# A change to a kernel

A Trainium2 kernel in Tile. Each change is traced through the code before it is run; then its result is given, and at the end why.

## The inputs

From the reference program:

~~~python
D_MODEL = 1024
BATCH = 1
SEQ = 512
DEPTH = 1
CHUNK = 64
EPS = 1e-6
D_MIX = D_MODEL
D_A = D_MIX // 2
A_HEADS = 4
A_HEAD_DIM = D_A // A_HEADS
GMLP_BLOCK = 128
D_B = D_MIX - D_A
B_HEADS = 4
B_KEY_DIM = D_B // B_HEADS
B_VAL_DIM = D_B // B_HEADS
D_BK = B_HEADS * B_KEY_DIM
D_BV = B_HEADS * B_VAL_DIM
D_IN = 2 * D_A + 2 * D_BK + 2 * D_BV
N_GROUPS = 4
EXPERTS_PER_GROUP = 8
N_EXPERTS = N_GROUPS * EXPERTS_PER_GROUP
TOP_K_IN_GROUP = 2
D_EXPERT = D_MODEL // 2
MOE_BLOCK = 256
DEPTH_2 = 2
N_MIXERS = 4
CONV_WIDTH = 3
CONV_DIM = D_MODEL
DIL_WINDOWS = (128, 512, 2048)
DIL_RATES = (1, 4, 16)
DIL_HEADS = 8
DIL_HEAD_DIM = D_MODEL // DIL_HEADS
DIL_DIM = DIL_HEADS * DIL_HEAD_DIM
SWA_HALF = 128
SWA_Q_HEADS = 16
SWA_KV_HEADS = 4
SWA_HEAD_DIM = 64
SWA_DIM = SWA_Q_HEADS * SWA_HEAD_DIM
DIFF_HEADS = 8
DIFF_HEAD_DIM = D_MODEL // (2 * DIFF_HEADS)
DIFF_DIM = DIFF_HEADS * 2 * DIFF_HEAD_DIM
Q_BLOCK = 128
ROPE_THETA = 10000.0
NORM_EPS = 1e-6
SUBLN_EPS = 1e-5
def setup_inputs(seed=0):
    out = dict(first_inputs(seed))
    for name, value in second_inputs(seed + 1).items():
        if name != "x":
            out[name + "_2"] = value
    return out
def setup_inputs(seed=0):
    import zlib
    import numpy as np
    out = dict(_drawn_inputs(seed))
    spreads = {}
    factors = {'gmlp_v_gain': 2.936,
     'hgrn_lower_bounds': 4.022,
     'b_group_router': 6.424,
     'b_expert_router': 3.454,
     'norm_g_2': 5.666,
     'final_g_2': 2.822}
    for name, (base, spread) in spreads.items():
        noise = np.random.default_rng([zlib.crc32(name.encode()), seed]).standard_normal(out[name].shape)
        drawn = base * np.exp(spread * noise) if base else spread * noise
        out[name] = __import__('jax').numpy.asarray(drawn.astype(out[name].dtype))
    for name, factor in factors.items():
        out[name] = (out[name] * factor).astype(out[name].dtype)
    return out
~~~

## The kernel

This version passes the check below. Parts that the changes do not touch are left out, as marked.

~~~python
from collections import deque
from functools import partial
from contextlib import ExitStack
import concourse.bass as bass
import concourse.tile as tile
from concourse import mybir
from concourse._compat import with_exitstack
F32 = mybir.dt.float32
F32R = mybir.dt.float32r
BF = mybir.dt.bfloat16
I32 = mybir.dt.int32
AF = mybir.ActivationFunctionType
OP = mybir.AluOpType
AX = mybir.AxisListType
PSUM = bass.MemoryType.PSUM
S, D = 512, 1024
KT = D // 128
NT = S // 128
NE, NG, EPG = 32, 4, 8
CAP = 64
NEXTRA = 8
NPAIR = NE // 2
HEADS = 8
EPS = 1e-6
BIG = 1.0e6
NEG = -1.0e30
SLOTS = 21
# ... lines 28 to 36 left out
):
    nc = tc.nc
    V, A, P, T = nc.vector, nc.scalar, nc.gpsimd, nc.tensor
    dbg = dbg or {}
    cp = ctx.enter_context(tc.tile_pool(name="const", bufs=1))
    wp = ctx.enter_context(tc.tile_pool(name="big", bufs=SLOTS))
    sp = ctx.enter_context(tc.tile_pool(name="small", bufs=2))
    pp = ctx.enter_context(tc.tile_pool(name="psum", bufs=8, space=PSUM))
    ctx.enter_context(tc.manual_schedule())
    live = [0]
    def W(shape, dt=F32, name="w"):
        live[0] += 1
        return wp.tile(shape, dt, tag="w", name=name)
    def free(*ts):
        live[0] -= len(ts)
    def bank(shape=(128, 512), name="ps"):
        return pp.tile(list(shape), F32, tag="b", name=name)
    def mm(o, l, r, start, stop):
        T.matmul(o, l, r, start=start, stop=stop)
    specs = []
    loaded, parts, wlive = {}, {}, [0]
    at = {"load": 0, "split": 0, "taken": 0, "reserve": 2, "ahead": 2, "depth": 2, "most": SLOTS}
    def want(src, shape, cut=True):
        specs.append((src, shape, cut))
        return len(specs) - 1
    def emit_load():
        j = at["load"]
        src, shape, _ = specs[j]
        loaded[j] = W(shape, name="ld")
        wlive[0] += 0 if specs[j][2] else 1
        nc.sync.dma_start(loaded[j], src)
        at["load"] = j + 1
    def emit_split(cuts=1):
        j = at["split"]
        while at["load"] <= j:
            emit_load()
        _, shape, cut = specs[j]
        at["split"] = j + 1
        if cut:
            raw = loaded.pop(j)
            hi = W(shape, F32R, name="hi")
            lo = W(shape, F32R, name="lo")
            parts[j] = (hi, lo)
            n = shape[1] // cuts
            for a in range(cuts):
                r = slice(a * n, (a + 1) * n)
                A.activation(hi[:, r], raw[:, r], AF.Copy)
                V.tensor_tensor(lo[:, r], raw[:, r], hi[:, r].bitcast(F32), op=OP.subtract)
                if a == cuts - 1:
                    free(raw)
                yield
    def pump():
        while (at["load"] < len(specs) and at["load"] - at["split"] < at["depth"]
               and live[0] < SLOTS - at["reserve"] and wlive[0] < at["most"]):
            emit_load()
    def presplit():
        j = at["split"]
        if j < at["load"] and j < at["taken"] + at["ahead"] and live[0] < SLOTS - 1 and specs[j][2]:
            for _ in emit_split():
                pass
    def get(j):
        while at["split"] <= j:
            for _ in emit_split():
                pass
        at["taken"] = j + 1
        return parts.pop(j) if specs[j][2] else loaded.pop(j)
    side, back = deque(), deque()
    def step(queue):
        while queue:
            try:
                next(queue[0])
                return
            except StopIteration:
                queue.popleft()
    def drain(queue=side):
        while queue:
            step(queue)
    def feat_spec(src, c0):
        return want(src[:, c0:c0 + 256].rearrange("(k p) f -> p k f", p=128), [128, 8, 256])
    def tok_spec(src, c0, order=(0, 1)):
        return [want(src[a * 512:(a + 1) * 512, c0:c0 + 512].rearrange("(k p) f -> p k f", p=128),
                     [128, 4, 512]) for a in order]
    xr = x[0].rearrange("(t p) d -> p t d", p=128)
    h = cp.tile([128, NT, D], F32, name="h")
# ... lines 121 to 129 left out
    for t in range(NT):
        nc.sync.dma_start(h[:, t, :], xr[:, t, :])
        if t == 0:
            nc.sync.dma_start(g1[:, 0, :], norm1_gain[0:1, :].to_broadcast([128, D]))
            emit_load()
    ident = cp.tile([128, 128], F32, name="ident")
    ones = cp.tile([128, 128], F32, name="ones")
    jp = cp.tile([128, 128], F32, name="jp")
    P.iota(jp, pattern=[[1, 128]], base=0, channel_multiplier=-1, allow_small_or_imprecise_dtypes=True)
    V.tensor_scalar(ident, jp, 0.0, None, op0=OP.is_equal)
    mhalf = cp.tile([128, 8], F32, name="mhalf")
    V.memset(mhalf, -0.5)
    def rstd(out, ss, n, eps, w):
        P.tensor_scalar(out, ss, 1.0 / n, eps, op0=OP.mult, op1=OP.add)
        P.tensor_tensor(out, out, mhalf[:, :w], op=OP.pow)
    class Split:
        def __init__(self):
            self.t = {}
        def quad(self, a):
            if a not in self.t:
                self.t[a] = [W([128, 4, 512], F32R, name=n) for n in ("ah", "al")]
            return self.t[a]
        def __getitem__(self, k):
            hi, lo = self.quad(k // 4)
            return hi[:, k % 4, :], lo[:, k % 4, :]
        def free(self):
            for t in self.t.values():
                free(*t)
    def sumsq(t, src, out, junk):
        if t % 4 == 2:
            V.scalar_tensor_tensor(junk[:, 1, :], src, 1.0, src, op0=OP.mult, op1=OP.mult, accum_out=out)
        else:
            A.activation(junk[:, 0, :], src, AF.Square, accum_out=out)
    def turn_split(dst, half, t, src):
        pt = bank()
        c = slice(t * 128, (t + 1) * 128)
        for k in range(4):
            T.transpose(pt[:, k * 128:(k + 1) * 128], src[:, k * 128:(k + 1) * 128], ident)
        p3 = pt.rearrange("p (k s) -> p k s", k=4)
        hi, lo = dst.quad(half)
        A.activation(hi[:, :, c], p3, AF.Copy)
        V.tensor_tensor(lo[:, :, c], p3, hi[:, :, c].bitcast(F32), op=OP.subtract)
    LB, NB2, BS, NGC, BM, CK, CC = 0, 8, 16, 20, 36, 84, 108
    NROW = 116
    rows = cp.tile([NROW, 128], F32, name="rows")
    cols = cp.tile([128, NROW], F32, name="cols")
    ph = ExitStack()
    hp_ = ph.enter_context(tc.tile_pool(name="phase1", bufs=1))
    smask = hp_.tile([128, 512], F32, name="smask")
    cm_f = hp_.tile([128, 128], F32, name="cm_f")
    cmask = hp_.tile([128, 128], I32, name="cmask")
    sv = hp_.tile([128, 4, 2, 4], F32, name="sv")
    so = hp_.tile([128, 4, 4, 2], F32, name="so")
    dec = hp_.tile([128, 4, 8], F32, name="dec")
    lbt = hp_.tile([128, 6, 4], F32, name="lbt")
    lb, oml = lbt[:, 0, :], lbt[:, 1, :]
    RUN = 6
    def run_group(ps, terms, first=True, last=True):
        terms = list(terms)
        for n, (l, r) in enumerate(terms):
            mm(ps, l, r, first and n == 0, last and n == len(terms) - 1)
            if n % RUN == RUN - 1:
                yield
    def passes(pairs):
        for lh, ll, rh, rl in pairs:
            yield lh, rh
            yield lh, rl
            yield ll, rh
    def feat_job(j, act, evac, m0):
        hi, lo = get(j)
        for m in range(2):
            ps = bank()
            c = slice(m * 128, (m + 1) * 128)
            yield from run_group(ps, passes(
                (hi[:, k, c], lo[:, k, c], *act[k]) for k in range(KT)))
            evac(m0 + m, ps)
        free(hi, lo)
    def half_pass(ps, w, act, t, a, first, last):
        c = slice(t * 128, (t + 1) * 128)
        return run_group(ps, passes(
            (act[4 * a + k][0][:, c], act[4 * a + k][1][:, c], w[0][:, k, :], w[1][:, k, :])
            for k in range(4)), first, last)
    def tok_job(js, act, evac, order=(0, 1)):
        ps = {}
        for n, a in enumerate(order):
            w = get(js[n])
            for t in range(NT):
                if n == 0:
                    ps[t] = bank()
                yield from half_pass(ps[t], w, act, t, a, n == 0, n == 1)
                if n == 1:
                    evac(t, ps[t])
            free(*w)
    def tile_job(js, act, evac, order=(0, 1)):
        wts = [get(j) for j in js]
        for t in range(NT):
            ps = bank()
            for n, a in enumerate(order):
                yield from half_pass(ps, wts[n], act, t, a, n == 0, n == 1)
            evac(t, ps)
        free(*[b for w in wts for b in w])
    def drive(gen, every=2, back_every=2):
        n = 0
        for _ in gen:
            n += 1
            pump()
            presplit()
            if n % every == 0:
                step(side)
            if n % back_every == 0:
                step(back)
    mods = {}
    def mod_task(l, eng):
        acc = W([128, 2, D], name="acc")
        m = cp.tile([128, 24], F32, name=f"mod{l}")
        wms = deque()
        todo = [(part, n) for part in range(3) for n in range(4)]
        def load(part, n):
            wm = W([128, 2, D], name="wm")
            eng.dma_start(wm, w_mod_2[l, n * 256:(n + 1) * 256, part * D:(part + 1) * D]
                          .rearrange("(k p) f -> p k f", p=128))
            wms.append(wm)
        load(*todo[0])
        for i, (part, n) in enumerate(todo):
            if i + 1 < len(todo):
                load(*todo[i + 1])
            yield
            wm = wms.popleft()
            dst = acc[:, part % 2, :]
            for k in range(2):
                s = cs[:, 2 * n + k:2 * n + k + 1]
                if n + k == 0:
                    V.tensor_scalar(dst, wm[:, k, :], s, None, op0=OP.mult)
                else:
                    V.scalar_tensor_tensor(dst, wm[:, k, :], s, dst, op0=OP.mult, op1=OP.add)
                yield
            free(wm)
            if n == 3:
                for _ in range(3):
                    yield
                pc = bank()
                for j in range(8):
                    mm(pc[:, j:j + 1], dst[:, j * 128:(j + 1) * 128], ones[:, 0:1], True, True)
                b = BM + 24 * l + 8 * part
                V.tensor_tensor(m[:, 8 * part:8 * part + 8], pc[:, :8], cols[:, b:b + 8], op=OP.add)
                yield
        V.scalar_tensor_tensor(m[:, 8:16], m[:, 8:16], 1.0, cols[:, NGC + 8 * l:NGC + 8 * l + 8],
# ... lines 277 to 280 left out
    def gate_rows(l, gb):
        for a in range(2):
            pt = bank()
            for k in range(4):
                T.transpose(pt[:, k * 128:(k + 1) * 128], mods[l][2][:, 4 * a + k:4 * a + k + 1].to_broadcast([128, 128]), ident)
            A.activation(gb[:, a * 512:(a + 1) * 512], pt, AF.Copy)
    cs = cp.tile([128, 8], F32, name="cs")
    xs = [W([128, 2, D], name="xs") for _ in range(2)]
    junk = W([128, 2, D], name="junk")
    ss1 = cp.tile([128, 8], F32, name="ss1")
    nT = Split()
    def norm1(t):
        x_t = xs[t // 2][:, t % 2, :]
        sumsq(t, h[:, t, :], ss1[:, t:t + 1], junk)
        rstd(ss1[:, 4 + t:5 + t], ss1[:, t:t + 1], D, EPS, 1)
        V.scalar_tensor_tensor(x_t, h[:, t, :], ss1[:, 4 + t:5 + t], g1[:, 0, :], op0=OP.mult, op1=OP.mult)
    def turn1(t):
        for half in range(2):
            turn_split(nT, half, t, xs[t // 2][:, t % 2, half * 512:(half + 1) * 512])
# ... lines 300 to 310 left out
    wsT = rowg[:, 3, :].rearrange("p (g j) -> p g j", g=4)
    nc.sync.dma_start(rowg[:, 0, :], gmlp_v_gain[0:1, :].to_broadcast([128, 512]))
    nc.sync.dma_start(rowg[:, 1, :], hgrn_out_gain[0:1, :].to_broadcast([128, 512]))
    nc.sync.dma_start(ws, gmlp_w_s[0].rearrange("g i j -> i g j"))
    pump()
    norm1(0)
    turn1(0)
# ... lines 318 to 332 left out
        pc = bank()
# ... lines 334 to 337 left out
        V.tensor_scalar(cm_f, jp, 0.0, None, op0=OP.is_ge)
# ... lines 339 to 358 left out
    IV = W([128, 4, 512], name="iv")
    def ev_i(t, ps):
        A.activation(IV[:, t, :], ps, AF.Copy)
# ... lines 362 to 364 left out
    HA, HB = {}, {}
    HO = W([128, 4, 512], name="ho")
    def ev_f(m, ps):
        F, K = HA[m // 2][:, m % 2, :], HA[m // 2][:, 2 + m % 2, :]
        A.activation(F, ps, AF.Sigmoid)
        V.tensor_scalar(F, F, oml[:, m:m + 1], lb[:, m:m + 1], op0=OP.mult, op1=OP.add)
        V.tensor_scalar(K, F, -1.0, 1.0, op0=OP.mult, op1=OP.add)
    def ev_q(m, ps):
        Q = HB[m // 2][:, m % 2, :]
        A.activation(Q, ps, AF.Sigmoid)
        V.tensor_tensor(Q, ps, Q, op=OP.mult)
    def ch(ap):
        return ap.rearrange("p (c s) -> p c s", s=64)
    hgrn_done = []
    def hgrn(a):
# ... lines 380 to 405 left out
        SC, KDT = ([hd[:, i + l, :] for l in range(2)] for i in (0, 2))
        ST = W([128, 2, 8, 128], name="st")
# ... lines 408 to 439 left out
        for l in range(2):
# ... lines 441 to 444 left out
            for n4 in range(4):
                c = slice(n4 * 128, (n4 + 1) * 128)
                if n4:
                    mm(po[:, c], SC[l][:, c], IV[:, n4, e], True, False)
                else:
                    for b in range(2):
                        mm(po[64 * b:64 * b + 64, c], SC[l][:, b * 64:(b + 1) * 64], IV[:, n4, e], True, b == 0)
                for n in range(max(2 * n4, 1), 2 * n4 + 2):
                    b = n % 2
                    mm(po[64 * b:64 * b + 64, c], B[l][:, n * 64:(n + 1) * 64], st[:, n, :], False, True)
            po3 = po.rearrange("p (t e) -> p t e", e=128)
            sq = sp.tile([128, 512], F32, name="sq", tag="sq")
            A.activation(sq, po, AF.Square)
            V.tensor_reduce(so[:, m, :, 0], sq.rearrange("p (t e) -> p t e", e=128), axis=AX.X, op=OP.add)
            rstd(so[:, m, :, 1], so[:, m, :, 0], 128, EPS, 4)
            V.tensor_tensor(HO[:, :, e], po3, so[:, m, :, 1:2].to_broadcast([128, 4, 128]), op=OP.mult)
            yield
        free(hb, hd, ST)
# ... lines 463 to 469 left out
    GV = W([128, 4, 512], name="gv")
    def ev_v(t, ps):
        gv = GV[:, t, :]
        A.activation(gv, ps, AF.Gelu)
        sq = sp.tile([128, 512], F32, name="sq", tag="sq")
        A.activation(sq, gv, AF.Square)
        V.tensor_reduce(sv[:, t, 0, :], sq.rearrange("p (g e) -> p g e", e=128), axis=AX.X, op=OP.add)
        rstd(sv[:, t, 1, :], sv[:, t, 0, :], 128, EPS, 4)
        g3 = gv.rearrange("p (g e) -> p g e", e=128)
        V.tensor_tensor(g3, g3, sv[:, t, 1, :, None].to_broadcast([128, 4, 128]), op=OP.mult)
        V.tensor_tensor(gv, gv, rowg[:, 0, :], op=OP.mult)
    drive(tok_job(j_v, nT, ev_v), every=1)
    MX = W([128, 4, 512], name="mx")
    def gmlp_mix():
        for n in range(4):
            pm = bank()
            for g in range(4):
                c = slice(g * 128, (g + 1) * 128)
                mm(pm[:, c], wsT[:, g, :], GV[:, n, c], True, True)
            V.tensor_tensor(MX[:, n, :].rearrange("p (g e) -> p g e", e=128),
                            pm.rearrange("p (g e) -> p g e", e=128),
                            cols[:, BS:BS + 4, None].to_broadcast([128, 4, 128]), op=OP.add)
            yield
        free(GV)
    side.append(gmlp_mix())
    cT = Split()
    def ev_g(t, ps):
        while len(hgrn_done) < 2:
            step(side)
        sg = sp.tile([128, 512], F32, name="sg", tag="sg")
        A.activation(sg, ps, AF.Sigmoid)
        V.tensor_tensor(sg, sg, ps, op=OP.mult)
        V.tensor_tensor(sg, sg, rowg[:, 1, :], op=OP.mult)
        V.tensor_tensor(HO[:, t, :], HO[:, t, :], sg, op=OP.mult)
    drive(tok_job(j_g, nT, ev_g))
    free(IV)
    def cat_b():
        yield
        yield
        for t in range(NT):
            turn_split(cT, 1, t, HO[:, t, :])
            yield
        free(HO)
    side.append(cat_b())
    def cat_a(t):
        yield
        turn_split(cT, 0, t, MX[:, t, :])
        yield
    def ev_u(t, ps):
        gu = sp.tile([128, 512], F32, name="gu", tag="sg")
        A.activation(gu, ps, AF.Gelu)
        V.tensor_tensor(MX[:, t, :], MX[:, t, :], gu, op=OP.mult)
        side.append(cat_a(t))
    drive(tok_job(j_u, nT, ev_u), every=1)
    nT.free()
    free(rowg)
    jg, ju, jd = {}, {}, {}
    for p in range(NPAIR):
        for d, w in ((jg, w_gate), (ju, w_up)):
            for a in range(2):
                for e in (2 * p, 2 * p + 1):
                    d[e, a] = want(w[0, e, a * 512:(a + 1) * 512, :].rearrange("(k q) f -> q k f", q=128),
                                   [128, 4, 512], False)
        for a in range(2):
            for e in (2 * p, 2 * p + 1):
                jd[e, a] = want(w_down[0, e, :, a * 512:(a + 1) * 512].rearrange("(k q) f -> q k f", q=128),
                                [128, 4, 512], False)
    def moe_get(j):
        at["split"] = at["taken"] = j + 1
        while at["load"] <= j:
            emit_load()
        return loaded.pop(j)
    ph.close()
    ph = ExitStack()
    rp = ph.enter_context(tc.tile_pool(name="phase2", bufs=1))
    def small(shape, name, dt=F32):
        return rp.tile(shape, dt, name=name)
    wr = small([128, KT, NG + NE], "wr", F32)
    rbias = small([128, NG + NE], "rbias", F32)
    io32 = small([128, NT, NE], "io32", F32)
    P.iota(io32, pattern=[[0, NT], [1, NE]], base=0, channel_multiplier=0, allow_small_or_imprecise_dtypes=True)
    io100 = small([128, NT, NE], "io100", F32)
    V.tensor_scalar(io100, io32, -100.0, None, op0=OP.add)
    io256 = small([128, 256], "io256", F32)
    P.iota(io256, pattern=[[1, 256]], base=0, channel_multiplier=0, allow_small_or_imprecise_dtypes=True)
    pcol = small([128, NPAIR + NEXTRA], "pcol", F32)
    P.iota(pcol, pattern=[[128, NPAIR + NEXTRA]], base=0, channel_multiplier=1, allow_small_or_imprecise_dtypes=True)
    ones_b = small([128, 128], "ones_b", BF)
    V.tensor_copy(ones_b, ones)
    tri_b = small([128, 128], "tri_b", BF)
    V.tensor_scalar(tri_b, jp, 0.0, None, op0=OP.is_gt)
    P.dma_start(wr[:, :, 0:NG], w_group_router[0].rearrange("(k p) g -> p k g", p=128))
    P.dma_start(wr[:, :, NG:], w_expert_router[0].rearrange("(k p) g -> p k g", p=128))
    P.dma_start(rbias[:, 0:NG], b_group_router[0:1, :].to_broadcast([128, NG]))
    P.dma_start(rbias[:, NG:], b_expert_router[0:1, :].to_broadcast([128, NE]))
    n2c = cols[:, NB2:NB2 + 8]
    V.tensor_tensor(wr, wr, n2c[:, :, None].to_broadcast([128, KT, NG + NE]), op=OP.mult)
    hH = [W([128, 2, D], F32R, name="hH") for _ in range(2)]
    hL = [W([128, 2, D], F32R, name="hL") for _ in range(2)]
    ss2 = small([128, 3, NT], "ss2")
    lg = small([128, NT, NG + NE], "lg")
    def route_half(t, a):
        c = slice(a * 512, (a + 1) * 512)
        sq = sp.tile([128, 512], F32, name="sq", tag="sq")
# ... lines 574 to 577 left out
        nr = sp.tile([128, 4, 128], F32, name="nr", tag="sg")
# ... lines 579 to 587 left out
        if a == 0:
            V.tensor_copy(lg[:, t, :], pl[:, :NG + NE])
        else:
            V.tensor_tensor(lg[:, t, :], lg[:, t, :], pl[:, :NG + NE], op=OP.add)
            V.scalar_tensor_tensor(lg[:, t, :], lg[:, t, :], r, rbias, op0=OP.mult, op1=OP.add)
            split_in(t)
        yield
    def split_in(t):
        r = ss2[:, 2, t:t + 1]
        H = hH[t // 2][:, t % 2, :]
        A.activation(H, h[:, t, :], AF.Copy, scale=r)
        V.scalar_tensor_tensor(hL[t // 2][:, t % 2, :], h[:, t, :], r, H.bitcast(F32), op0=OP.mult, op1=OP.subtract)
    def ev_o(a):
        def ev(t, ps):
            c = slice(a * 512, (a + 1) * 512)
            V.tensor_tensor(h[:, t, c], h[:, t, c], ps, op=OP.add)
            side.append(route_half(t, a))
        return ev
    at["depth"], at["reserve"], at["most"] = 30, 4, 8
    drive(tok_job(j_o[0], cT, ev_o(0), (1, 0)), every=1)
    drain(back)
    free(MX)
    at["reserve"] = 2
    drive(tile_job(j_o[1], cT, ev_o(1), (1, 0)), every=1)
    cT.free()
    if "h1" in dbg:
        nc.sync.dma_start(dbg["h1"].rearrange("(t p) d -> p t d", p=128), h)
    at["reserve"], at["most"] = 0, 14
    pump()
    drain()
    def bc(ap, shape):
        return ap.to_broadcast(shape)
    gl = lg[:, :, 0:NG]
    el = lg[:, :, NG:]
# ... lines 622 to 627 left out
    mb = small([128, NT, NE], "mb", BF)
    def first_max(src, n, io, m, idx, oh, tmp):
        V.tensor_reduce(m, src, axis=AX.X, op=OP.max)
        V.tensor_tensor(tmp, src, bc(m[:, :, None], [128, NT, n]), op=OP.is_equal)
        V.scalar_tensor_tensor(tmp, tmp, -100.0, io, op0=OP.mult, op1=OP.add)
        V.tensor_reduce(idx, tmp, axis=AX.X, op=OP.min)
        V.tensor_tensor(oh, io100, bc(idx[:, :, None], [128, NT, n]), op=OP.is_equal) if n == NE else \
            V.tensor_tensor(oh, io100[:, :, :NG], bc(idx[:, :, None], [128, NT, n]), op=OP.is_equal)
    first_max(gl, NG, io32[:, :, :NG], gm, gi, ga, gb)
    V.tensor_tensor(gb, gl, bc(gm[:, :, None], [128, NT, NG]), op=OP.subtract)
    A.activation(gb, gb, AF.Exp)
    V.tensor_scalar(ga, ga, -NEG, NEG, op0=OP.mult, op1=OP.add)
# ... lines 640 to 646 left out
    V.tensor_tensor(mb, on1[0], on1[1], op=OP.add)
    pr = bank()
    for t in range(NT):
        c = slice(t * NE, (t + 1) * NE)
        for u in range(t + 1):
            mm(pr[:, c], ones_b if u < t else tri_b, mb[:, u, :], u == 0, u == t)
    c = slice(NT * NE, (NT + 1) * NE)
    for u in range(NT):
        mm(pr[:, c], ones_b, mb[:, u, :], u == 0, u == NT - 1)
    rk = small([128, 2, NT], "rk")
    cnt = small([128, NE], "cnt")
    for c in range(2):
        V.tensor_tensor(eb, pr[:, :NT * NE].rearrange("p (t e) -> p t e", e=NE), on1[c], op=OP.mult)
        V.tensor_reduce(rk[:, c, :], eb, axis=AX.X, op=OP.add)
    V.tensor_copy(cnt, pr[:, NT * NE:(NT + 1) * NE])
    sl, ov = small([128, 2, NT], "sl"), small([128, 2, NT], "ov")
    V.tensor_scalar(sl, ii, float(CAP), 100.0 * CAP, op0=OP.mult, op1=OP.add)
    V.tensor_tensor(sl, sl, rk, op=OP.add)
    V.tensor_scalar(ov, rk, float(CAP), BIG, op0=OP.is_ge, op1=OP.mult)
    V.tensor_tensor(sl, sl, ov, op=OP.add)
    V.tensor_reduce(gs, gb, axis=AX.X, op=OP.add)
    V.tensor_tensor(tq, mx[:, 1, :], mx[:, 0, :], op=OP.subtract)
    A.activation(w2, tq, AF.Exp)
    V.tensor_scalar(w1, w2, 1.0, None, op0=OP.add)
    V.tensor_tensor(w1, w1, gs, op=OP.mult)
    V.reciprocal(w1, w1)
    V.tensor_tensor(w2, w2, w1, op=OP.mult)
    RW = W([128, 4, 512], name="RW")
    def rows_of(n, src):
        pt = bank()
        for t in range(NT):
            T.transpose(pt[:, t * 128:(t + 1) * 128], bc(src[:, t:t + 1], [128, 128]), ident)
        if n % 2:
            A.activation(RW[:, n, :], pt, AF.Copy)
        else:
            V.tensor_copy(RW[:, n, :], pt)
    for n, src in enumerate((sl[:, 0, :], sl[:, 1, :], w1, w2)):
        rows_of(n, src)
    at["reserve"], at["most"] = 0, 12
    pump()
    XT, OT, OHT = {}, {}, {}
    wsl = small([128, 2, NPAIR + NEXTRA], "wsl")
    s256 = small([128, 2, NT], "s256")
    def gather(q):
        V.tensor_scalar(s256, sl, -256.0 * q, None, op0=OP.add)
        og = W([128, 2, NT, 256], F32R, name="og")
        ohr = og[:, 0]
        for t in range(NT):
            V.tensor_scalar(og[:, 1, t, :], io256, s256[:, 0, t:t + 1], None, op0=OP.is_equal)
            V.scalar_tensor_tensor(ohr[:, t, :], io256, s256[:, 1, t:t + 1], og[:, 1, t, :].bitcast(F32),
                                   op0=OP.is_equal, op1=OP.add)
        XT[q] = W([128, KT, 256], name="XT")
        for k in range(KT):
            px = bank()
            n = 0
            for t in range(NT):
                for src in (hH, hL):
                    mm(px[:, :256], src[t // 2][:, t % 2, k * 128:(k + 1) * 128], ohr[:, t, :], n == 0, n == 7)
                    n += 1
            A.activation(XT[q][:, k, :], px[:, :256], AF.Copy, scale=n2c[:, k:k + 1])
        free(og)
    def two_half(ps, lhs, ws, n):
        for k in range(n):
            for e in range(2):
                mm(ps[64 * e:64 * e + 64], lhs(e, k), ws[e, k // 4][:, k % 4, :], k == 0, k == n - 1)
    def pair(p, fetch, between, last=False, drop=False):
        X = XT[p // 2]
        off = (p % 2) * 128
        ms = W([128, 4, 512], name="ms")
        sil, ht = ms[:, 0, :], ms[:, 1, :]
        tmp = sp.tile([128, 512], F32, name="tmp", tag="sq")
        oht = sp.tile([128, 512], F32R, name="oht", tag="sg")
        pc = pcol[:, p:p + 1]
        V.tensor_scalar(tmp, RW[:, 0, :], pc, None, op0=OP.is_equal)
        V.scalar_tensor_tensor(oht, RW[:, 1, :], pc, tmp, op0=OP.is_equal, op1=OP.add)
        for c in range(2):
            V.scalar_tensor_tensor(tmp, RW[:, c, :], pc, RW[:, 2 + c, :], op0=OP.is_equal, op1=OP.mult,
                                   accum_out=wsl[:, c, p:p + 1])
        V.tensor_tensor(wsl[:, 0, p:p + 1], wsl[:, 0, p:p + 1], wsl[:, 1, p:p + 1], op=OP.add)
        def wfree(ws):
            wlive[0] -= len(ws)
            free(*ws.values())
            ws.clear()
            pump()
        pg, pu = bank(), bank()
        for n, ps in enumerate((pg, pu)):
            for a in range(2):
                ws = {(e, 0): fetch(n, e, a) for e in range(2)}
                for k in range(4):
                    for e in range(2):
                        mm(ps[64 * e:64 * e + 64], X[:, 4 * a + k, off + 64 * e:off + 64 * e + 64],
                           ws[e, 0][:, k, :], a + k == 0, 4 * a + k == 7)
                wfree(ws)
        if drop:
            free(X)
        A.activation(sil, pg, AF.Silu)
        V.tensor_tensor(sil, sil, pu, op=OP.mult)
        between()
        pt = bank()
        for k in range(4):
            T.transpose(pt[:, k * 128:(k + 1) * 128], sil[:, k * 128:(k + 1) * 128], ident)
        A.activation(ht, pt, AF.Copy)
        free(ms)
        O = W([128, 2, D], F32R, name="O")
        OT[p] = (O[:, 0, :], O[:, 1, :], O)
        OHT[p] = oht
        for a in range(2):
            po = bank()
            c = slice(a * 512, (a + 1) * 512)
            ws = {(e, 0): fetch(2, e, a) for e in range(2)}
            two_half(po, lambda e, k: ht[:, k * 128 + 64 * e:k * 128 + 64 * e + 64], ws, 4)
            wfree(ws)
            A.activation(OT[p][0][:, c], po, AF.Copy, scale=wsl[:, 0, p:p + 1])
            V.scalar_tensor_tensor(OT[p][1][:, c], po, wsl[:, 0, p:p + 1], O[:, 0, c].bitcast(F32),
                                   op0=OP.mult, op1=OP.subtract)
            if last:
                combine(p, (a,))
    def combine(p, halves=(0, 1)):
        for t in range(NT):
            for a in halves:
                c = slice(a * 512, (a + 1) * 512)
                pb = bank()
                for n in range(2):
                    mm(pb, OHT[p][:, t * 128:(t + 1) * 128], OT[p][n][:, c], n == 0, n == 1)
                V.tensor_tensor(h[:, t, c], h[:, t, c], pb, op=OP.add)
        if halves[-1] == 1:
            free(OT[p][2])
    def static(p):
        return lambda n, e, a: moe_get(jd[2 * p + e, a] if n == 2 else (jg, ju)[n][2 * p + e, a])
    gather(0)
    for p in range(NPAIR):
        def between():
            if p:
                combine(p - 1)
            if p % 2 and p < NPAIR - 1:
                gather(p // 2 + 1)
        pair(p, static(p), between, p == NPAIR - 1, p % 2)
        at["most"] = 10
    xb, xe = small([128, 4, NE], "xb"), small([1, 16, NE], "xe")
    xi, xj = small([1, 17], "xi", I32), small([1, 16], "xj")
    xbas = small([128, 2, NT], "xbas")
    V.tensor_scalar(xb[:, 0, :], cnt, float(CAP), None, op0=OP.is_gt)
    for n in range(2, S // CAP):
        V.scalar_tensor_tensor(xb[:, 0, :], cnt, float(CAP * n), xb[:, 0, :], op0=OP.is_gt, op1=OP.add)
    V.tensor_tensor_scan(xb[:, 1, :], ones[:, :NE], xb[:, 0, :], 0.0, op0=OP.mult, op1=OP.add)
    V.tensor_tensor(xb[:, 2, :], xb[:, 1, :], xb[:, 0, :], op=OP.subtract)
    V.tensor_tensor(xe, xb[0:1, 1:2, :].to_broadcast([1, 16, NE]), io256[0:1, 0:16, None].to_broadcast([1, 16, NE]),
                    op=OP.is_le)
    V.tensor_reduce(xj, xe, axis=AX.X, op=OP.add)
    V.tensor_scalar(xi[:, 0:16], xj, float(NE - 1), None, op0=OP.min)
    V.tensor_copy(xi[:, 16:17], xb[0:1, 1, NE - 1:NE])
    n_more = nc.values_load(xi[0:1, 16:17], min_val=0, max_val=16)
    def dynamic(j):
        ex = [nc.sync.value_load(xi[0:1, 2 * j + e:2 * j + e + 1], min_val=0, max_val=NE - 1) for e in range(2)]
        def fetch(n, e, a):
            t = W([128, 4, 512], name="wx")
            wlive[0] += 1
            src = (w_gate, w_up, w_down)[n][0, bass.ds(ex[e], 1)]
            src = src[:, :, a * 512:(a + 1) * 512] if n == 2 else src[:, a * 512:(a + 1) * 512, :]
            nc.sync.dma_start(t, src.rearrange("o (k q) f -> q (o k) f", q=128))
            return t
        return fetch
    def more_codes():
        for c in range(2):
            V.tensor_tensor(eb, on1[c], xb[:, 2:3, :].to_broadcast([128, NT, NE]), op=OP.mult)
            V.tensor_reduce(xbas[:, c, :], eb, axis=AX.X, op=OP.add)
        V.tensor_scalar(xbas, xbas, float(CAP), CAP * (NE - 1.0), op0=OP.mult, op1=OP.add)
        V.tensor_tensor(xbas, xbas, rk, op=OP.add)
        V.tensor_scalar(ov, rk, float(CAP), -BIG, op0=OP.is_lt, op1=OP.mult)
        V.tensor_tensor(sl, xbas, ov, op=OP.add)
        rows_of(0, sl[:, 0, :])
        rows_of(1, sl[:, 1, :])
    def more(j):
        gather(NPAIR // 2 + j // 2)
        pair(NPAIR + j, dynamic(j), lambda: None, True, True)
    at["most"] = 0
    with tc.If(n_more > 0):
        more_codes()
        more(0)
    with tc.If(n_more > 2):
        for j in range(1, NEXTRA):
            with tc.If(n_more > 2 * j):
                more(j)
    at["most"] = 10
    free(*hL, *hH, RW)
    ph.close()
    ph = ctx.enter_context(ExitStack())
    rp = ph.enter_context(tc.tile_pool(name="phase3", bufs=1))
    if "h2" in dbg:
        nc.sync.dma_start(dbg["h2"].rearrange("(t p) d -> p t d", p=128), h)
    def load_row(src):
        t = W([128, 2, D], name="row")
        nc.scalar.dma_start(t[:, 0, :], src.to_broadcast([128, D]))
        return t
    ci = conv_w_in_2[0]
    j_c = [[feat_spec(ci, g * D + 256 * j) for g in (1, 2, 0, 3)] for j in range(4)]
    j_co = [tok_spec(conv_w_out_2[0], 512 * a) for a in range(2)]
    di = dil_w_in_2[0]
    j_d = [[feat_spec(di, g * D + 256 * hp) for g in (3, 4, 5, 0, 1, 2, 6, 7)] for hp in range(4)]
    j_do = [tok_spec(dil_w_out_2[0], 512 * a) for a in range(2)]
    def norm_part(t, xs2, junk, ss, fg=None):
        c = h[:, t, :]
        if fg is not None:
            sumsq(t, c, ss[:, 0, t:t + 1], junk)
            rstd(ss[:, 1, t:t + 1], ss[:, 0, t:t + 1], D, EPS, 1)
            V.scalar_tensor_tensor(c, c, ss[:, 1, t:t + 1], fg[:, 0, :], op0=OP.mult, op1=OP.mult)
        sumsq(t + 1, c, ss[:, 2, t:t + 1], junk)
        rstd(ss[:, 3, t:t + 1], ss[:, 2, t:t + 1], D, EPS, 1)
        V.tensor_scalar(xs2[t // 2][:, t % 2, :], c, ss[:, 3, t:t + 1], None, op0=OP.mult)
    def norm_evac(l, banks, dst, order=False):
        sh, sc, _ = mods[l]
        for k in range(KT):
            val = sp.tile([128, 512], F32, name="sq", tag="sq")
            src, out_ = banks[k], val
            if order:
                src = src.rearrange("p (i c) -> p c i", c=4)
                out_ = val.rearrange("p (c i) -> p c i", c=4)
            hi, lo = dst[k]
            A.activation(out_, src, AF.Identity, bias=sh[:, k:k + 1], scale=sc[:, k:k + 1])
            if k % 2:
                A.activation(hi, val, AF.Copy)
            else:
                V.tensor_copy(hi, val)
            V.tensor_tensor(lo, val, hi.bitcast(F32), op=OP.subtract)
    def transposes(t, xs2, banks, ks):
        for k in ks:
            T.transpose(banks[k][:, t * 128:(t + 1) * 128], xs2[t // 2][:, t % 2, k * 128:(k + 1) * 128], ident)
    at.update(ahead=2, depth=2, reserve=2, most=SLOTS)
    fg = load_row(final_gain[None, :])
    xs = [W([128, 2, D], name="xs") for _ in range(2)]
    junk = W([128, 2, D], name="junk")
    ssx = rp.tile([128, 4, NT], F32, name="ssx")
    banks = [bank(name="tb") for _ in range(KT)]
    for t in range(NT):
        norm_part(t, xs, junk, ssx, fg)
        transposes(t, xs, banks, range(KT))
    if "x2" in dbg:
        nc.sync.dma_start(dbg["x2"].rearrange("(t p) d -> p t d", p=128), h)
    free(*xs, junk, fg)
    hT = Split()
    norm_evac(0, banks, hT)
    yT = Split()
    back.append(mod_task(1, P))
    consts2 = {}
    def mask_task():
        rope = rp.tile([128, 4, 512], F32, name="rope")
        nc.scalar.dma_start(rope[:, 0, :], rope_cos)
        nc.scalar.dma_start(rope[:, 1, :], rope_sin)
        msk = rope[:, 2:4, :].bitcast(BF).rearrange("p a (b f) -> p (a b) f", b=2)
        for c in range(4):
            md = sp.tile([128, 512], F32, name="md", tag="sg")
            P.iota(md.rearrange("p (c j) -> p c j", c=4), pattern=[[-1, 4], [-4, 128]], base=c,
                   channel_multiplier=4, allow_small_or_imprecise_dtypes=True)
            V.tensor_tensor(md, md, md, op=OP.mult)
            V.tensor_scalar(msk[:, c, :], md, 4096.0, NEG, op0=OP.is_gt, op1=OP.mult)
            yield
        m2k = rp.tile([128, 256], F32, name="m2k")
        V.tensor_tensor(m2k[:, 0:128], jp, jp, op=OP.mult)
        V.tensor_scalar(m2k[:, 0:128], m2k[:, 0:128], 4096.0, NEG, op0=OP.is_gt, op1=OP.mult)
        md = sp.tile([128, 512], F32, name="md", tag="sg")
        mi = md[:, 0:128].bitcast(I32)
        V.tensor_scalar(mi, jp, 0.25, None, op0=OP.mult)
        V.tensor_scalar(md[:, 128:256], mi, 4.0, None, op0=OP.mult)
        V.tensor_tensor(md[:, 128:256], md[:, 128:256], jp, op=OP.is_equal)
        V.tensor_scalar(m2k[:, 128:256], md[:, 128:256], -NEG, NEG, op0=OP.mult, op1=OP.add)
        consts2["m"] = (rope, msk, m2k)
        yield
    back.append(mask_task())
    CV = {}
    def ev_conv(j, g):
        def ev(m, ps):
            if g == 0 and m == 0:
                CV[j] = W([128, 2, 2, 512], name="cv")
            k = 2 * j + m
# ... lines 921 to 929 left out
            elif g == 2:
                V.tensor_tensor(cv, ps, cv, op=OP.mult)
            else:
                A.activation(t, ps, AF.Silu)
                V.tensor_tensor(cv, cv, t, op=OP.mult)
                hi, lo = yT[k]
                A.activation(hi, cv, AF.Copy)
                V.tensor_tensor(lo, cv, hi.bitcast(F32), op=OP.subtract)
                if m == 1:
                    free(CV[j])
        return ev
    for j in range(4):
        for g in range(4):
# ... lines 943 to 945 left out
    def gated(l, gb):
        gate_rows(l, gb)
        def add(t, a, ps):
            c = slice(a * 512, (a + 1) * 512)
            tm = sp.tile([128, 512], F32, name="sg", tag="sg")
            V.tensor_tensor(tm, ps, gb[:, c], op=OP.mult)
            V.tensor_tensor(h[:, t, c], h[:, t, c], tm, op=OP.add)
        return add
    xs = [W([128, 2, D], name="xs") for _ in range(2)]
    junk = W([128, 2, D], name="junk")
    gb0 = W([128, 2, D], name="gb")
    add0 = gated(0, gb0[:, 0, :])
    def ev_co(a, t, ps):
        add0(t, a, ps)
        if a == 1:
            norm_part(t, xs, junk, ssx)
# ... lines 962 to 971 left out
    hT = Split()
    norm_evac(1, banks, hT, True)
    rope, msk, m2k = consts2["m"]
    yT = Split()
    QK, ZV = {}, {}
    SCALE = 128.0 ** -0.5
    def ev_rope(hp, g, kq):
        def ev(m, ps):
            dst = QK[hp, g][:, 2 * kq + m, :]
            sw = sp.tile([128, 512], F32, name="sq", tag="sq")
            A.activation(sw[0:64], ps[64:128], AF.Copy)
            A.activation(sw[64:128], ps[0:64], AF.Copy)
            V.tensor_tensor(dst, ps, rope[:, 0, :], op=OP.mult)
            P.tensor_tensor(sw, sw, rope[:, 1, :], op=OP.mult)
            V.tensor_tensor(dst, dst, sw, op=OP.add)
        return ev
    def v_job(hp):
        hi, lo = get(j_d[hp][6])
        v = ZV[hp][:, 2:4, :].rearrange("p a (b f) -> p (a b) f", b=2)
        for t in range(NT):
            ps = bank()
            c = slice(t * 128, (t + 1) * 128)
            yield from run_group(ps[:, :256], passes(
                (hT[k][0][:, c], hT[k][1][:, c], hi[:, k, :], lo[:, k, :])
                for k in range(KT)))
            A.activation(v[:, t, :], ps[:, :256], AF.Copy)
        free(hi, lo)
    def ev_z(hp):
        def ev(m, ps):
            A.activation(ZV[hp][:, m, :], ps, AF.Silu)
        return ev
    st8 = rp.tile([128, 2, 8], F32, name="st8")
    def attend(hp, m):
# ... lines 1005 to 1007 left out
        v = ZV[hp][:, 2:4, :].rearrange("p a (b f) -> p (a b) f", b=2)[:, :, m * 128:(m + 1) * 128]
        at_ = W([128, 2, 1024], name="at")
        pT = W([128, 4, 512], name="pT")
        def score(c):
            cs_ = slice(c * 128, (c + 1) * 128)
            s1, s2 = bank(), bank()
            mm(s1, q[0][:, cs_], k_[0], True, True)
            for g in (1, 2):
                mm(s2[:, (g - 1) * 128:g * 128], q[g][:, cs_], k_[g][:, cs_], True, True)
            p = at_[:, c % 2, :]
            st = st8[:, c % 2, :]
# ... lines 1019 to 1026 left out
        def turn(c):
            pt = bank()
            for j in range(4):
                T.transpose(pt[:, j * 128:(j + 1) * 128], at_[:, c % 2, j * 128:(j + 1) * 128], ident)
            A.activation(pT[:, :, c * 128:(c + 1) * 128], pt.rearrange("p (j s) -> p j s", j=4), AF.Copy)
# ... lines 1032 to 1044 left out
        y = sp.tile([128, 512], F32, name="sq", tag="sq")
# ... lines 1046 to 1048 left out
        A.activation(hi, y, AF.Copy)
        V.tensor_tensor(lo, y, hi.bitcast(F32), op=OP.subtract)
        free(at_, pT)
        if m == 1:
# ... lines 1053 to 1071 left out
    ssf = rp.tile([128, 2, NT], F32, name="ssf")
    outr = out[0].rearrange("(t p) d -> p t d", p=128)
    def ev_do(a, t, ps):
        add1(t, a, ps)
        if a == 1:
            c = h[:, t, :]
            sumsq(t, c, ssf[:, 0, t:t + 1], junk)
            rstd(ssf[:, 1, t:t + 1], ssf[:, 0, t:t + 1], D, EPS, 1)
            V.scalar_tensor_tensor(ot[t // 2][:, t % 2, :], c, ssf[:, 1, t:t + 1], fg2[:, 0, :],
                                   op0=OP.mult, op1=OP.mult)
            nc.sync.dma_start(outr[:, t, :], ot[t // 2][:, t % 2, :])
# ... lines 1083 to 1086 left out
_INS = ['x', 'norm1_gain', 'w_in', 'gmlp_v_gain', 'gmlp_w_s', 'gmlp_b_s', 'hgrn_lower_bounds',
# ... lines 1088 to 1091 left out
def _rope_tables():
    import numpy as np
    inv = np.float32(10000.0) ** (-np.arange(0, 128, 2, dtype=np.float32) / np.float32(128))
    ang = np.arange(S, dtype=np.float32)[:, None] * inv[None, :].astype(np.float32)
    order = np.arange(S).reshape(128, 4).T.reshape(-1)
    c, s = np.cos(ang)[order].T, np.sin(ang)[order].T
    return (np.ascontiguousarray(np.concatenate([c, c], 0), np.float32),
            np.ascontiguousarray(np.concatenate([-s, s], 0), np.float32))
def kernel(**inputs):
# ... lines 1101 to 1108 left out
    for name, a in given.items():
        arrays[f"in_{name}_dram"] = a
        args.append(nc.dram_tensor(f"in_{name}_dram", a.shape, mybir.dt.from_np(a.dtype),
                                   kind="ExternalInput").ap())
    args.append(nc.dram_tensor("out_0_dram", (1, S, D), F32, kind="ExternalOutput").ap())
# ... lines 1114 to 1118 left out
~~~

## The check

Each version is built for the chip and then run in the instruction-level simulator with its race detector on. The run must end, and the outputs must be finite and agree with the reference within bounds. A version can fail by a data race, a semaphore race, a deadlock, NaN or inf, wrong values, a read of memory that it has not written, or a refusal by the build. The simulator fills memory that was never written with NaN and refuses most reads of bytes that still belong to an earlier tile. Tile gives a tile its slot at its first write; tiles of one tag take their slots in the order in which the code first writes them, while other ready work may be reordered; a deadlock over slots is found when the kernel is built. The race detector takes semaphore waits and drains, with what follows from them, as order. Queue order serves between TensorE's matmuls and transposes, except in the row-tile case below; on another engine it does not order a compute instruction's write after an earlier compute instruction's read, whatever the distance. It also counts as data races, when nothing orders them, two engines on one PSUM bank and 32-partition quadrant, reads included; two matmuls from different row tiles of one tiling mode into one bank and quadrant; and two Pool instructions in which different Q7 cores both read or both write the same 16 partitions, the cores being counted from each operand's start partition. A wait on an engine's compute instruction covers its earlier compute instructions. Most reads of SBUF or PSUM bytes last written under another tensor's name are refused, padding included.

## Change 1, to the kernel above

~~~diff
--- before.py
+++ after.py
@@ -55,7 +55,7 @@
         T.matmul(o, l, r, start=start, stop=stop)
     specs = []
     loaded, parts, wlive = {}, {}, [0]
-    at = {"load": 0, "split": 0, "taken": 0, "reserve": 2, "ahead": 2, "depth": 2, "most": SLOTS}
+    at = {"load": 0, "split": 0, "taken": 0, "reserve": 2, "ahead": 2, "depth": 2, "most": SLOTS, "last": 10000}
     def want(src, shape, cut=True):
         specs.append((src, shape, cut))
         return len(specs) - 1
@@ -86,7 +86,7 @@
                     free(raw)
                 yield
     def pump():
-        while (at["load"] < len(specs) and at["load"] - at["split"] < at["depth"]
+        while (at["load"] < min(at["last"], len(specs)) and at["load"] - at["split"] < at["depth"]
                and live[0] < SLOTS - at["reserve"] and wlive[0] < at["most"]):
             emit_load()
     def presplit():
@@ -672,7 +672,7 @@
     V.reciprocal(w1, w1)
     V.tensor_tensor(w2, w2, w1, op=OP.mult)
     RW = W([128, 4, 512], name="RW")
-    def rows_of(n, src):
+    def rows_of(RW, n, src):
         pt = bank()
         for t in range(NT):
             T.transpose(pt[:, t * 128:(t + 1) * 128], bc(src[:, t:t + 1], [128, 128]), ident)
@@ -680,15 +680,16 @@
             A.activation(RW[:, n, :], pt, AF.Copy)
         else:
             V.tensor_copy(RW[:, n, :], pt)
+    WT = RW
     for n, src in enumerate((sl[:, 0, :], sl[:, 1, :], w1, w2)):
-        rows_of(n, src)
+        rows_of(RW, n, src)
     at["reserve"], at["most"] = 0, 12
     pump()
     XT, OT, OHT = {}, {}, {}
     wsl = small([128, 2, NPAIR + NEXTRA], "wsl")
     s256 = small([128, 2, NT], "s256")
-    def gather(q):
-        V.tensor_scalar(s256, sl, -256.0 * q, None, op0=OP.add)
+    def gather(q, codes=None):
+        V.tensor_scalar(s256, sl if codes is None else codes, -256.0 * q, None, op0=OP.add)
         og = W([128, 2, NT, 256], F32R, name="og")
         ohr = og[:, 0]
         for t in range(NT):
@@ -709,7 +710,7 @@
         for k in range(n):
             for e in range(2):
                 mm(ps[64 * e:64 * e + 64], lhs(e, k), ws[e, k // 4][:, k % 4, :], k == 0, k == n - 1)
-    def pair(p, fetch, between, last=False, drop=False):
+    def pair(p, fetch, RW, between, last=False, drop=False):
         X = XT[p // 2]
         off = (p % 2) * 128
         ms = W([128, 4, 512], name="ms")
@@ -720,7 +721,7 @@
         V.tensor_scalar(tmp, RW[:, 0, :], pc, None, op0=OP.is_equal)
         V.scalar_tensor_tensor(oht, RW[:, 1, :], pc, tmp, op0=OP.is_equal, op1=OP.add)
         for c in range(2):
-            V.scalar_tensor_tensor(tmp, RW[:, c, :], pc, RW[:, 2 + c, :], op0=OP.is_equal, op1=OP.mult,
+            V.scalar_tensor_tensor(tmp, RW[:, c, :], pc, WT[:, 2 + c, :], op0=OP.is_equal, op1=OP.mult,
                                    accum_out=wsl[:, c, p:p + 1])
         V.tensor_tensor(wsl[:, 0, p:p + 1], wsl[:, 0, p:p + 1], wsl[:, 1, p:p + 1], op=OP.add)
         def wfree(ws):
@@ -773,29 +774,21 @@
             free(OT[p][2])
     def static(p):
         return lambda n, e, a: moe_get(jd[2 * p + e, a] if n == 2 else (jg, ju)[n][2 * p + e, a])
-    gather(0)
-    for p in range(NPAIR):
-        def between():
-            if p:
-                combine(p - 1)
-            if p % 2 and p < NPAIR - 1:
-                gather(p // 2 + 1)
-        pair(p, static(p), between, p == NPAIR - 1, p % 2)
-        at["most"] = 10
     xb, xe = small([128, 4, NE], "xb"), small([1, 16, NE], "xe")
     xi, xj = small([1, 17], "xi", I32), small([1, 16], "xj")
     xbas = small([128, 2, NT], "xbas")
-    V.tensor_scalar(xb[:, 0, :], cnt, float(CAP), None, op0=OP.is_gt)
-    for n in range(2, S // CAP):
-        V.scalar_tensor_tensor(xb[:, 0, :], cnt, float(CAP * n), xb[:, 0, :], op0=OP.is_gt, op1=OP.add)
-    V.tensor_tensor_scan(xb[:, 1, :], ones[:, :NE], xb[:, 0, :], 0.0, op0=OP.mult, op1=OP.add)
-    V.tensor_tensor(xb[:, 2, :], xb[:, 1, :], xb[:, 0, :], op=OP.subtract)
-    V.tensor_tensor(xe, xb[0:1, 1:2, :].to_broadcast([1, 16, NE]), io256[0:1, 0:16, None].to_broadcast([1, 16, NE]),
-                    op=OP.is_le)
-    V.tensor_reduce(xj, xe, axis=AX.X, op=OP.add)
-    V.tensor_scalar(xi[:, 0:16], xj, float(NE - 1), None, op0=OP.min)
-    V.tensor_copy(xi[:, 16:17], xb[0:1, 1, NE - 1:NE])
-    n_more = nc.values_load(xi[0:1, 16:17], min_val=0, max_val=16)
+    def count_more():
+        V.tensor_scalar(xb[:, 0, :], cnt, float(CAP), None, op0=OP.is_gt)
+        for n in range(2, S // CAP):
+            V.scalar_tensor_tensor(xb[:, 0, :], cnt, float(CAP * n), xb[:, 0, :], op0=OP.is_gt, op1=OP.add)
+        V.tensor_tensor_scan(xb[:, 1, :], ones[:, :NE], xb[:, 0, :], 0.0, op0=OP.mult, op1=OP.add)
+        V.tensor_tensor(xb[:, 2, :], xb[:, 1, :], xb[:, 0, :], op=OP.subtract)
+        V.tensor_tensor(xe, xb[0:1, 1:2, :].to_broadcast([1, 16, NE]), io256[0:1, 0:16, None].to_broadcast([1, 16, NE]),
+                        op=OP.is_le)
+        V.tensor_reduce(xj, xe, axis=AX.X, op=OP.add)
+        V.tensor_scalar(xi[:, 0:16], xj, float(NE - 1), None, op0=OP.min)
+        V.tensor_copy(xi[:, 16:17], xb[0:1, 1, NE - 1:NE])
+        return nc.values_load(xi[0:1, 16:17], min_val=0, max_val=16)
     def dynamic(j):
         ex = [nc.sync.value_load(xi[0:1, 2 * j + e:2 * j + e + 1], min_val=0, max_val=NE - 1) for e in range(2)]
         def fetch(n, e, a):
@@ -813,21 +806,40 @@
         V.tensor_scalar(xbas, xbas, float(CAP), CAP * (NE - 1.0), op0=OP.mult, op1=OP.add)
         V.tensor_tensor(xbas, xbas, rk, op=OP.add)
         V.tensor_scalar(ov, rk, float(CAP), -BIG, op0=OP.is_lt, op1=OP.mult)
-        V.tensor_tensor(sl, xbas, ov, op=OP.add)
-        rows_of(0, sl[:, 0, :])
-        rows_of(1, sl[:, 1, :])
+        V.tensor_tensor(xbas, xbas, ov, op=OP.add)
+        for c in range(2):
+            rows_of(RX, c, xbas[:, c, :])
     def more(j):
-        gather(NPAIR // 2 + j // 2)
-        pair(NPAIR + j, dynamic(j), lambda: None, True, True)
-    at["most"] = 0
-    with tc.If(n_more > 0):
-        more_codes()
-        more(0)
-    with tc.If(n_more > 2):
-        for j in range(1, NEXTRA):
-            with tc.If(n_more > 2 * j):
-                more(j)
-    at["most"] = 10
+        gather(NPAIR // 2 + j // 2, xbas)
+        pair(NPAIR + j, dynamic(j), RX, lambda: None, True, True)
+    RX = W([128, 2, 512], name="RX")
+    P.memset(RX, 0.0)
+    gather(0)
+    LATE = NPAIR - 2
+    n_more = None
+    for p in range(NPAIR):
+        if p == LATE:
+            combine(p - 1)
+            at["most"] = 0
+            with tc.If(n_more > 0):
+                more_codes()
+                more(0)
+            with tc.If(n_more > 2):
+                for j in range(1, NEXTRA):
+                    with tc.If(n_more > 2 * j):
+                        more(j)
+            at["most"] = 0
+        def between():
+            if p and p != LATE:
+                combine(p - 1)
+            if p % 2 and p < NPAIR - 1:
+                gather(p // 2 + 1)
+        at["last"] = jg[2 * LATE, 0] if p < LATE else len(specs)
+        pair(p, static(p), RW, between, p == NPAIR - 1, p % 2)
+        at["most"] = 10 if p < LATE else 0
+        if p == 0:
+            n_more = count_more()
+    free(RX)
     free(*hL, *hH, RW)
     ph.close()
     ph = ctx.enter_context(ExitStack())
~~~

### Trace

1. The hunks, in order.
 - `at` gains `"last": 10000`; `pump` stops at `min(at["last"], len(specs))`.
 - `rows_of` takes its target tile; `WT = RW`.
 - `gather(q, codes=None)` reads `sl` or `codes` into `s256`.
 - `pair` takes `RW` as an argument; weights come from `WT[:, 2 + c, :]`.
 - The expert loop moves below; the counting of extra blocks becomes `count_more()`.
 - `more_codes` writes its codes into `xbas` and `RX` instead of `sl` and `RW`; `more` passes those.
 - New tile `RX` (tag "w", [128, 2, 512]), cleared by `P.memset`. The loop places the two `If` blocks before pair 14, and `at["last"]`, `at["most"]` steer the loads. `RX` is freed at the end.

2. `last` before the loop: it is 10000, so `min` gives `len(specs)`, and nothing changes in phase 1 or in the early weight loads. In the loop, each pair adds 4 gate, 4 up and 4 down specs, 12 in all, with `jg[2p, 0]` first. For p < 14, `last` is the first spec of pair 14. Pair 13's pumps therefore stop with exactly pairs 0 to 13 loaded, and no weight tile is in flight across the `If` blocks.

3. What does `last` hold afterwards? At p = 14 and 15 it is `len(specs)` at that time. Phase 3 appends specs with `want`, and `at.update(ahead=2, depth=2, reserve=2, most=SLOTS)` does not touch `last`. So `pump` loads nothing in phase 3. Does a consumer then miss its load? `get` runs `emit_split`, which has `while at["load"] <= j: emit_load()`. Each load is issued on demand, and `presplit` is guarded by `j < at["load"]`. At no point are more tiles live than with prefetch. This costs time and leaves the values alone.

4. Loads in pairs 14 and 15: `most` is 0, so `wfree`'s `pump` does nothing, and `moe_get` issues each load itself. `wlive` goes up in `emit_load` and in `fetch`, down in `wfree`. Balanced.

5. Slots, with 21 in tag "w". At `at["reserve"], at["most"] = 0, 14; pump()` the printed live tiles are hH 2 and hL 2, so 14 weights give 18. RW makes 19, and the pump at most 12 adds none. New: RX makes 20. `gather(0)`: og 21, `XT[0]` 22. Before the change that count was 21. Is it a deadlock?

6. A slot is taken at first write. `XT[0]`'s first write is the ScalarE activation for k = 0, which now needs a release. The weights are released by pair 0's matmuls, which need XT, so only og can give its slot, after the matmuls of k = 7. Do those need the activation of k = 0? Each k takes one `bank()`, and there are 8 banks for 8 k's. The earlier banks (`pr`, the four `pt` of `rows_of`) are evacuated by VectorE or ScalarE instructions that precede the XT write on their queues and do not depend on it. TensorE can thus fill all eight px banks with no evacuation, og ends, XT takes its slot, and the eight activations follow. It closes by exactly eight banks, provided the builder lets ready TensorE work go past the waiting ScalarE write.

7. Pair 0 next. Live by count: 4 + RW + RX + XT + 14 = 21, and ms makes 22. But ms is first written by `A.activation(sil, pg, AF.Silu)`, after the gate and up matmuls. The four `wfree` calls give: first to 12 weights, no load; then each frees 2 and loads 2. Physical at that write: 6 + XT + ms + 12 = 20. With O, and ms still read through `ht`, it is 21. This fits.

8. Middle trip, p = 1: start 6 + XT + O + 12 = 20, with most 10 letting the weights fall to 10; ms makes 19; XT is dropped, `combine(0)` frees O, then og and XT: at most 20 with ms still held. Later trips before pair 14 start at 18. In the `If` blocks: 6 + XT[7] + og + XT + ms + O + a few wx. Room remains.

9. `count_more` after pair 0: it reads `cnt`, `ones` and `io256`, all written earlier and not rewritten, and writes `xb, xe, xj, xi`. Are `xi` and `xb` still the same at p = 14? No printed line between writes them. `n_more` is loaded once, at p = 0, and used by the `If`s at p = 14; it is a value returned from `values_load`, and is set before use.

10. `more_codes`: `eb`, `on1`, `rk`, `ov` are as before. `V.tensor_tensor(xbas, xbas, ov, op=OP.add)` is elementwise in place, VectorE on SBUF. `rows_of(RX, c, xbas[:, c, :])` transposes into a bank; c = 0 is copied by VectorE, c = 1 by ScalarE, both into [128, 512] slices of RX. `pair` reads only RX 0 and 1; the weights come from RW 2 and 3, untouched.

11. Is `xbas` or RX read unwritten? Both are written under `n_more > 0`; later reads sit under `n_more > 2`, which implies the first. RX is in any case written by `P.memset`, legal for GpSimd as RX is SBUF. `xbas` now lives from the first `If` to the second; its pool `phase2` has bufs=1 and closes after both, so nothing takes its bytes between.

12. Does the skipped write to `sl` matter? RW must stay static, since pairs 14 and 15 run after the `If`s with RW rows built from the original `sl`. That holds: `gather(7)` at p = 13 used `sl`, and RW is never rewritten.

13. Combines: p = 14 runs `combine(13)` before the `If`s, and `between` skips it with `p != LATE`. p = 15 combines 14 in `between` and 15 by `last`. Each once. `XT[7]` survives the `If`s, as `more` uses keys 8 to 11. The `oht` tag "sg" has 2 buffers: OHT[13]'s last read precedes the first extra pair's, and each extra pair combines its own before the next. Additions to `h` change order only, a float32 rounding matter.

14. Races: RX is written by GpSimd, then VectorE and ScalarE, through one tile, so Tile orders them. The neighbouring Pool work at the memset is not on RX. PSUM banks come from the same pool with evacuations as before; the Trainium skill's PSUM page forbids two engines on one bank and quadrant, and each `pt` of `rows_of` and `pair` is read by one engine after the transposes.

15. Weighing: no value, race or unwritten read was found. The riskiest access is `XT[0]`'s first write with 21 tiles held, closed by the eight px banks that let og end. A residual risk is a builder that cannot pass that point, and a tile first written inside an `If` and read in a later one. The forecast is a pass, with deadlock as the next likeliest.

Verdict before the run: it passes the check (chance of passing: 73 in 100).

### Result

The version deadlocked.

~~~text
DeadlockException: Deadlock detected!
Tile og_4482 (needed by I-4460, BassTileConditionalBlock from kernel.py::824) is waiting for a slot of tag 'w' of pool 'big' (bufs=21); only 7 of that tag's slots are held (by RW_1893, RX_1925, XT_4318, hH_1412, hH_1413, hL_1414, hL_1415), but this control-flow block can't start until as many are free as its body uses.
If the tiles on a line above must be live at the same time, raise bufs= for their tag or give some of them another tag.
  line 1126, in kernel: with _tile.TileContext(nc) as tc:
~~~

## Trying a fix

The message refuses the block at line 824, `with tc.If(n_more > 0):`: its first tile `og` finds seven of 21 slots held, so 14 are free, fewer than the body uses. `more(0)` writes 16 "w" tiles: `og`, `XT`, `ms`, `O` and twelve `wx`. The old place left five held (`hH` 2, `hL` 2, `RW`) and 16 free. Moving the `If` before pair 14 keeps `XT[7]` live, and `RX` adds another. Step 8 counted only a few `wx`. Both extra tiles must live across the blocks, so the repair shrinks the body: the four down weights reuse the gate tiles, leaving twelve, in every nested `more` too. A neighbouring slot risk is the stale `last`: without prefetch, `get` needs raw, hi and lo together in phase 3, so `last` is reset there.

~~~diff
--- before.py
+++ after.py
@@ -792,6 +792,11 @@
     def dynamic(j):
         ex = [nc.sync.value_load(xi[0:1, 2 * j + e:2 * j + e + 1], min_val=0, max_val=NE - 1) for e in range(2)]
+        ring = {}
         def fetch(n, e, a):
-            t = W([128, 4, 512], name="wx")
+            if n < 2:
+                ring[n, e, a] = W([128, 4, 512], name="wx")
+            else:
+                live[0] += 1
+            t = ring[n % 2, e, a]
             wlive[0] += 1
             src = (w_gate, w_up, w_down)[n][0, bass.ds(ex[e], 1)]
@@ -884,5 +889,5 @@
         for k in ks:
             T.transpose(banks[k][:, t * 128:(t + 1) * 128], xs2[t // 2][:, t % 2, k * 128:(k + 1) * 128], ident)
-    at.update(ahead=2, depth=2, reserve=2, most=SLOTS)
+    at.update(ahead=2, depth=2, reserve=2, most=SLOTS, last=10000)
     fg = load_row(final_gain[None, :])
     xs = [W([128, 2, D], name="xs") for _ in range(2)]
~~~

Twelve tiles fit the 14 free slots. The down loads rewrite gate tiles only after their matmuls, an order Tile supplies, and those matmuls need no later load, so no cycle arises. `live` still balances because the reuse adds one before `wfree` subtracts. Phase 3 regains its earlier load sequence. The remaining risk is how the builder counts the second, nested `If`, or a fault in the late pairs that the deadlock hid; a pass is likelier. Chance of passing: 77 in 100.

The patched version deadlocked.

~~~text
DeadlockException: Deadlock detected!
Tile og_4718 (needed by I-4715, BassTileConditionalBlock from kernel.py::832) is waiting for a slot of tag 'w' of pool 'big' (bufs=21); only 7 of that tag's slots are held (by RW_1893, RX_1925, XT_4318, hH_1412, hH_1413, hL_1414, hL_1415), but this control-flow block can't start until as many are free as its body uses.
If the tiles on a line above must be live at the same time, raise bufs= for their tag or give some of them another tag.
  line 1131, in kernel: with _tile.TileContext(nc) as tc:
~~~

### A second try, on top of the first

The first patch fell short. It added five lines, so line 824 is now 829, and the block there is accepted with its twelve tiles. The message names 832, the next block, `with tc.If(n_more > 2):`. Again seven "w" slots are held and 14 free. Its body is not one `more` but seven, for j = 1 to 7: 84 tiles counted by name. The refusal shows that the builder wants more than 14 for that nest. The old place, with five held, offered it 16; the move and `RX` took two. A repair must offer the builder bodies no larger than the accepted one. The outer `If` only skips the inner ones together, since `n_more > 2` is the j = 1 condition, so seven separate blocks do the same work, each with twelve tiles.

~~~diff
--- before.py
+++ after.py
@@ -830,8 +830,7 @@
                 more_codes()
                 more(0)
-            with tc.If(n_more > 2):
-                for j in range(1, NEXTRA):
-                    with tc.If(n_more > 2 * j):
-                        more(j)
+            for j in range(1, NEXTRA):
+                with tc.If(n_more > 2 * j):
+                    more(j)
             at["most"] = 0
         def between():
~~~

Each separate block writes the same twelve "w" tiles as the accepted one, against 14 free, and the message shows that the first block's tiles are given back before the next is placed. Conditions and order of `more(j)` are unchanged; `xbas` and `RX` are still written first, under a weaker condition. The risk left is in code the build has not yet reached: pairs 14 and 15 with loads on demand. Chance of passing: 80 in 100.

The patched version passed the check.

The patch cures the fault for the check; the patched version was not run on a chip. It gives up the outer `If` that skipped seven blocks at once, and prefetching down weights past their gate matmuls. Nothing proves the `last` reset alone. The stale `last` was no added slot risk: `get` holds raw, hi and lo together with prefetch too, and without it no more tiles are live, as step 3 argued. "Both extra tiles must live across the blocks" is false: `gather(7)` could follow them. "No larger than the accepted one" is too strict: 14 would fit.

## Why change 1 failed

A conditional block is placed as one unit: the message says that it cannot start until as many slots are free as its body uses. Before the change both blocks stood behind the loop, where every static `XT` was gone. The second refusal adds that a nest can want more than one inner block's tiles: one twelve-tile block fitted, seven nested did not. The printed runs leave the exact rule open.

On a chip. The build stops while the instructions are being ordered, so no program exists and nothing reaches a chip.

The trace in hindsight. Step 8 went wrong: "In the `If` blocks: 6 + XT[7] + og + XT + ms + O + a few wx. Room remains." It counted only the tiles live at once inside the block, as for straight-line code, although the block can't start until as many slots are free as its body uses. The step's own base of 6 plus `XT[7]` would have given the slots free at entry.

Steps 5 and 6 spent the slot suspicion on `XT[0]`; both messages come from the later blocks, so ordering was not stopped there, and the patched version passes that point unchanged. Step 2 is borne out: no weight tile is among those held. Step 15 ranked deadlock next, but for that first squeeze, not for this count.

To carry over. When a conditional block is moved or its body grows, or a tile is kept live across it, count every tile of the tag that its body makes and compare that with the slots free at its entry, not only the peak of live tiles inside: if all fit, the block can start; if not, it may be refused. A block that holds further blocks may need more than its largest inner one, but not always the sum: before the change, seven nested bodies of sixteen tiles were placed with 16 slots free by count.
